# A change to a kernel

A Trainium2 kernel in Tile for eight cores. Each change is traced through the code before it is run; then its result is given, and at the end why.

## The inputs

From the reference program:

~~~python
D_MODEL = 1024
BATCH = 1
SEQ = 1024
DEPTH = 1
D_MIX = D_MODEL
GDN_HEADS = 4
GDN_DK = 128
GDN_DV = 128
MLSTM_HEADS = 4
MLSTM_DK = 128
MLSTM_DV = 128
N_DIR = 2
CONV_K = 5
CHUNK = 64
PEER_HEADS = 8
PEER_NKEYS = 128
PEER_N = PEER_NKEYS * PEER_NKEYS
PEER_DKEY = 256
PEER_TOPK = 16
PEER_BLOCK = 128
EPS = 1e-6
GDN_QK = GDN_HEADS * GDN_DK
GDN_V = GDN_HEADS * GDN_DV
ML_QK = MLSTM_HEADS * MLSTM_DK
ML_V = MLSTM_HEADS * MLSTM_DV
SPLIT_SIZES = (GDN_QK, GDN_QK, GDN_V, GDN_V, N_DIR * GDN_HEADS, N_DIR * GDN_HEADS,
               ML_QK, ML_QK, ML_V, ML_V, N_DIR * MLSTM_HEADS, N_DIR * MLSTM_HEADS)
D_IN = sum(SPLIT_SIZES)
kernel_name = "hybrid_gdn_mlstm_peer_block"
_drawn_inputs = setup_float32
def setup_float32(seed: int = 0) -> dict:
    key = jax.random.key(0)
    ks = jax.random.split(key, 20)
    f32 = jnp.float32
    nrm = lambda k, shp, sc: jax.random.normal(k, shp, f32) * sc
    dt = jnp.exp(jax.random.uniform(ks[5], (DEPTH, N_DIR, GDN_HEADS), f32,
                                    np.log(1e-3).astype(np.float32), np.log(1e-1).astype(np.float32)))
    return {
        "x": nrm(ks[0], (BATCH, SEQ, D_MODEL), 1.0),
        "norm1_g": 1.0 + nrm(ks[1], (DEPTH, D_MODEL), 0.02),
        "w_in": nrm(ks[2], (DEPTH, D_MODEL, D_IN), D_MODEL ** -0.5),
        "conv_w": nrm(ks[3], (DEPTH, 2 * GDN_QK + GDN_V, CONV_K), CONV_K ** -0.5),
        "gdn_a_log": jnp.log(jax.random.uniform(ks[4], (DEPTH, N_DIR, GDN_HEADS), f32, 1.0, 16.0)),
        "gdn_dt_bias": jnp.log(jnp.expm1(dt)),
        "gdn_norm_g": 1.0 + nrm(ks[6], (DEPTH, GDN_DV), 0.02),
        "mlstm_i_bias": nrm(ks[7], (DEPTH, N_DIR, MLSTM_HEADS), 0.1),
        "mlstm_f_bias": jax.random.uniform(ks[8], (DEPTH, N_DIR, MLSTM_HEADS), f32, 3.0, 6.0),
        "mlstm_norm_g": 1.0 + nrm(ks[9], (DEPTH, ML_V), 0.02),
        "w_out": nrm(ks[10], (DEPTH, D_MIX, D_MODEL), D_MIX ** -0.5),
        "norm2_g": 1.0 + nrm(ks[11], (DEPTH, D_MODEL), 0.02),
        "peer_wq": nrm(ks[12], (DEPTH, D_MODEL, PEER_HEADS * PEER_DKEY), D_MODEL ** -0.5),
        "peer_keys": nrm(ks[13], (DEPTH, PEER_HEADS, 2, PEER_NKEYS, PEER_DKEY // 2), (PEER_DKEY // 2) ** -0.5),
        "peer_u": nrm(ks[14], (DEPTH, PEER_N, D_MODEL), D_MODEL ** -0.5),
        "peer_v": nrm(ks[15], (DEPTH, PEER_N, D_MODEL), PEER_HEADS ** -0.5),
        "normf_g": 1.0 + nrm(ks[16], (D_MODEL,), 0.02),
    }
def setup_float32(seed=0):
    import zlib
    import numpy as np
    out = dict(_drawn_inputs(seed))
    spreads = {}
    factors = {'gdn_norm_g': 35.623,
     'mlstm_i_bias': 7.752,
     'mlstm_norm_g': 41.871,
     'normf_g': 23.404,
     'norm2_g': 16.866}
    for name, (base, spread) in spreads.items():
        noise = np.random.default_rng([zlib.crc32(name.encode()), seed]).standard_normal(out[name].shape)
        drawn = base * np.exp(spread * noise) if base else spread * noise
        out[name] = __import__('jax').numpy.asarray(drawn.astype(out[name].dtype))
    for name, factor in factors.items():
        out[name] = (out[name] * factor).astype(out[name].dtype)
    return out
def setup_inputs():
    return {k: jnp.asarray(v).astype(jnp.bfloat16) for k, v in setup_float32(0).items()}
~~~

## The kernel

This version passes the check below. Parts that the changes do not touch are left out, as marked.

~~~python
import numpy as np
import concourse.bass as bass
import concourse.tile as tile
from concourse import mybir
from concourse.kernels.custom_comms.mesh import tile_mesh_allgather_device, tile_mesh_alltoall_device
dt = mybir.dt
F32, F16, BF, I32 = dt.float32, dt.float16, dt.bfloat16, dt.int32
ALU = mybir.AluOpType
ACT = mybir.ActivationFunctionType
AX = mybir.AxisListType
GROUPS = [list(range(8))]
ALL = ("core_a", "core_b", "hbm")
EPS = 1e-6
# ... lines 14 to 16 left out
def _consts():
# ... lines 18 to 48 left out
    ci = np.concatenate([np.tile(i[None, :], (128, 1)), np.tile(np.array(codes)[None, :], (128, 1))], 1).astype(np.int32)
    return c16, c32, perm, core, ci
def kernel(tc, ins, outs):
    nc = tc.nc
    T, V, S, G, Y = nc.tensor, nc.vector, nc.scalar, nc.gpsimd, nc.sync
# ... lines 54 to 62 left out
    def bc(ap, n):
        return ap.unsqueeze(2).to_broadcast([ap.shape[0], ap.shape[1], n])
    def bcm(ap, n):
        return ap.unsqueeze(1).to_broadcast([ap.shape[0], n, ap.shape[1]])
    v8 = lambda ap: ap.rearrange("p (a b) -> p a b", a=8)
    def dbg(name, ap):
        if DBG is not None:
            DBG(nc, name, ap)
    win = ins["w_in"][0].rearrange("(k p) c -> p k c", p=128)
    x = ins["x"][0]
    cpool = tc.alloc_tile_pool(name="cst", bufs=1)
# ... lines 74 to 77 left out
    ci = cpool.tile([128, 178], I32, name="ci")
    id16, J16, m_bd, m_o16, m_o32, m_o64, m_sl, m_iu, iota = (c16[:, 128 * n : 128 * n + 128] for n in range(9))
    id32, tri32, one32 = (c32[:, 128 * n : 128 * n + 128] for n in range(3))
# ... lines 81 to 86 left out
    rs16 = cpool.tile([128, 1], F32, name="rs16")
    lnq = cpool.tile([128, 1], F32, name="lnq")
    V.memset(lnq[:], float(-0.5 * np.log(128.0)))
    big = tc.alloc_tile_pool(name="big", bufs=1)
    UT = big.tile([128, 8, 2048], BF, name="UT")
# ... lines 92 to 98 left out
    def P1():
        return ps.tile([128, 512], F32, tag="b1", name="b1", bufs=5)
    def P16():
        return ps.tile([128, 1024], F16, tag="b1", name="b1h", bufs=5)
    def Q1():
        return ps.tile([128, 512], F32, tag="bg", name="bg", bufs=3)
# ... lines 105 to 107 left out
    HS = [slice(0, 512), slice(512, 1024)]
    with tc.block(name="front", schedule_with_timeline_sim=True):
        Y.dma_start(out=perm[:], in_=permd[bass.ds(dd, 1), :, :].rearrange("a p f -> (a p) f"))
# ... lines 111 to 123 left out
        S.dma_start(out=g1T[:], in_=ins["norm1_g"][0].rearrange("(k p) -> p k", p=128), allow_slow_non_contiguous=True)
        S.dma_start(out=core[:], in_=cored[bass.ds(pid, 1), :, :].rearrange("a p f -> (a p) f"))
        Y.dma_start(out=Wgt[:, :, 0:16], in_=win[:, :, 2048:2064])
        Y.dma_start(out=Wgt[:, :, 16:32], in_=win[:, :, 4112:4128])
# ... lines 128 to 133 left out
        Y.dma_start(out=c16[:], in_=c16d[:, :])
# ... lines 135 to 140 left out
        Y.dma_start(out=c32[:], in_=c32d[:, :])
# ... lines 142 to 144 left out
        Y.dma_start(out=xo[:], in_=x[bass.ds(pid * 128, 128), :])
        Wz8 = big.tile([128, 8, 512], BF, name="Wz0", tag="sc")
        Y.dma_start(out=Wz8[:], in_=win[:, :, 1536:2048])
        Wz9 = [pA.tile([128, 4, 512], BF, name=f"Wz1{hf}", tag=f"z{hf}") for hf in range(2)]
        for hf in range(2):
# ... lines 150 to 153 left out
        Y.dma_start(out=ngr[:, 0:128], in_=ins["gdn_norm_g"][0].partition_broadcast(128))
        Y.dma_start(out=ngr[:, 128:640], in_=ins["mlstm_norm_g"][0].partition_broadcast(128))
        G.tensor_scalar(ngb[:], ngr, 128.0**0.5, None, op0=ALU.mult)
        Y.dma_start(out=ci[:], in_=cid[:, :])
        Y.dma_start_transpose(out=keysT[:].rearrange("p a b -> p (a b)").unsqueeze(1), in_=ins["peer_keys"][0].rearrange("h q k d -> (h q k) d"))
# ... lines 159 to 162 left out
        def rsqrt(out, in_, scale, tmpname, bias=None):
# ... lines 164 to 169 left out
        def rsq(out, in_, e):
            S.activation(out, in_, ACT.Ln, bias=e)
            S.activation(out, out, ACT.Exp, scale=-0.5)
# ... lines 173 to 304 left out
        def decay(n):
            h4 = slice(n * 4, n * 4 + 4)
            pgb = P1()
            for b in range(4):
                for i in range(2):
                    T.matmul(pgb[:, b * 128 : b * 128 + 128], lhsT=ghl[:, i, n * 4 + b : n * 4 + b + 1].to_broadcast([128, 128]), rhs=m_iu, start=i == 0, stop=i == 1)
            dif = pw.tile([128, 4, 128], F32, name="dif", tag="dif")
            V.tensor_tensor(dif[:], v4(pgb[:]), bc(gcum[:, h4], 128), op=ALU.subtract)
# ... lines 313 to 315 left out
            for b in range(4):
                S.activation(Dm[:, n * 4 + b, :], dif[:, b, :], ACT.Exp, scale=-1.0, bias=lnb[:, n * 4 + b : n * 4 + b + 1])
            V.tensor_tensor(Dm[:, h4, :], Dm[:, h4, :], bcm(m_sl, 4), op=ALU.mult)
            S.activation(GQ[:, h4, 128:256], v4(pgb[:]), ACT.Exp)
            S.activation(DT[:, h4, :], dmn[:], ACT.Exp)
            G.tensor_tensor(DT[:, h4, :], DT[:, h4, :], bcm(m_iu, 4), op=ALU.mult)
        def colexp():
            S.activation(eg[:], gcum, ACT.Exp)
            S.activation(gt[:], gl, ACT.Exp)
            V.tensor_tensor(egl[:], gl, gcum, op=ALU.subtract)
            S.activation(egl[:], egl[:], ACT.Exp)
            V.tensor_tensor(nbe[:], nbeta[:], eg[:], op=ALU.mult)
            G.tensor_tensor(GQ[:, :, 0:128], bcm(id16, 8), bc(gt[:], 128), op=ALU.mult)
# ... lines 329 to 339 left out
        Mb = big.tile([128, 1024], F32, name="Mb", tag="x2")
        enm = pA.tile([128, 8], F32, name="enm")
        avd = dpool.tile([8, 128], F32, name="avd")
        def runmax():
            V.memset(pre[:], 0.0)
            V.tensor_tensor_scan(pre[:, 1:9], cs[:, 24:32], cs[:, 24:32], 0.0, op0=ALU.add, op1=ALU.bypass)
            V.tensor_tensor(Fc[:], cs[:, 16:24], pre[:, 0:8], op=ALU.add)
            V.tensor_tensor(av[:], zg[:, :, 2], Fc[:], op=ALU.subtract)
            pa = P1()
            T.transpose(pa[0:8, 0:128], av[:], id32)
# ... lines 350 to 352 left out
        def runmax2():
# ... lines 354 to 356 left out
            pm = Q1()
            for b in range(8):
                T.matmul(pm[:, b : b + 1], lhsT=Mb[0:1, b * 128 : b * 128 + 128], rhs=one32[0:1, 0:1], start=True, stop=True)
            V.tensor_tensor(enm[:], Fc[:], pm[:, 0:8], op=ALU.add)
            S.activation(enm[:], enm[:], ACT.Exp, scale=-1.0)
        Pm = [pA.tile([128, (8 - j) * 128], F16, name=f"Pm{j}") for j in range(8)]
        def decays(j0, n):
            for j in range(j0, j0 + n):
                w = (8 - j) * 128
                S.activation(Pm[j][:, 0:w], Mb[:, j * 128 :], ACT.Exp, scale=-1.0, bias=av[:, j : j + 1])
                G.affine_select(Pm[j][:, 0:128], Pm[j][:, 0:128], pattern=[[1, 128]], compare_op=ALU.is_ge, fill=0.0, base=0, channel_multiplier=-1)
        def qk(hf):
            kT, qT = cvs[1], cvs[0]
            pq = Q1()
            for b in range(4):
                sl = slice((hf * 4 + b) * 128, (hf * 4 + b) * 128 + 128)
                T.matmul(pq[:, b * 128 : b * 128 + 128], lhsT=kT[:, sl], rhs=qT[:, sl], start=True, stop=True)
            h4 = slice(hf * 4, hf * 4 + 4)
            V.tensor_tensor(QK[:, h4, :], v4(pq[:]), DT[:, h4, :], op=ALU.mult)
            G.tensor_tensor(GQ[:, h4, 128:256], v4(qT[:, HS[hf]]), GQ[:, h4, 128:256], op=ALU.mult)
        def ktok():
            ptk = Q16()
            for b in range(8):
                T.transpose(ptk[:, b * 128 : b * 128 + 128], cvs[1][:, b * 128 : b * 128 + 128], id16)
            ktv = pw.tile([128, 8, 128], F16, name="ktv", tag="xn")
            S.copy(ktv[:], v8(ptk[:]))
            G.tensor_tensor(VK[:, :, 128:256], ktv[:], bc(nbe[:], 128), op=ALU.mult)
            G.tensor_tensor(kd[:], ktv[:], bc(egl[:], 128), op=ALU.mult)
        def vtok():
            ptv = Q16()
            for b in range(8):
                T.transpose(ptv[:, b * 128 : b * 128 + 128], cvs[2][:, b * 128 : b * 128 + 128], id16)
            ktv = pw.tile([128, 8, 128], F16, name="ktv", tag="xn")
            S.copy(ktv[:], v8(ptv[:]))
            G.tensor_tensor(VK[:, :, 0:128], ktv[:], bc(beta[:], 128), op=ALU.mult)
        def mproj(g, n):
            p = proj(Q1, g, n)
            if g == 3:
                S.copy(mq[:, HS[n]], p[:])
            else:
                S.mul(mk[:, HS[n]], p[:], 128.0**-0.5)
        hos = {}
        def own_h():
            jk = pw.tile([128, 1024], BF, name="jk", tag="dif")
            xon = pw.tile([128, 1024], F16, name="xn", tag="xn")
            S.activation(jk[:], xo[:], ACT.Square, accum_out=ss[:, 8:9])
            rsqrt(rs[:, 8:9], ss[:, 8:9], 1.0 / 1024, "rt1")
            V.tensor_scalar(xon[:], xo[:], rs[:, 8:9], None, op0=ALU.mult)
            hos["n"] = xon
        def own_t():
            xon = hos["n"]
            pt = Q16()
            for k in range(8):
                T.transpose(pt[:, k * 128 : k * 128 + 128], xon[:, k * 128 : k * 128 + 128], id16)
            hoT = pw.tile([128, 8, 128], F16, name="hoT", tag="xn")
            V.tensor_tensor(hoT[:], v8(pt[:]), bc(g1T[:], 128), op=ALU.mult)
            hos["t"] = hoT
        def bg_qv():
            taps(0)
            projpad(Q1, 0, 0)
            yield
            projpad(Q1, 0, 1)
# ... lines 419 to 422 left out
            convsilu(Q1, 0, 0)
            yield
            projpad(Q1, 2, 0)
            yield
            convsilu(Q1, 0, 1)
            yield
            projpad(Q1, 2, 1)
            yield
            l2n(Q1, 0, 0)
            mproj(4, 0)
            yield
            l2n(Q1, 0, 1)
            runmax2()
            yield
            convsilu(Q1, 2, 0)
# ... lines 438 to 442 left out
            convsilu(Q1, 2, 1)
# ... lines 444 to 453 left out
        def bg_ml():
            own_t()
            hoT = hos["t"]
            yield
            decays(0, 2)
            def gzmm(n):
                p = Q1()
                for k in range(8):
                    T.matmul(p[:], lhsT=hoT[:, k, :], rhs=Wz8[:, k, :] if n == 0 else Wz9[k // 4][:, k % 4, :], start=k == 0, stop=k == 7)
                t = pw.tile([128, 512], F32, name="gzt", tag="se")
                S.activation(t[:], p[:], ACT.Exp, scale=-1.0)
                S.activation(t[:], t[:], ACT.Ln, bias=1.0)
                S.activation(t[:], t[:], ACT.Exp, scale=-1.0)
                return p, t
            def gzev(n, p, t):
                gv = gz[:, n, :, :]
                if n == 0:
                    V.tensor_tensor(t[:], p[:], t[:], op=ALU.mult)
                    G.tensor_tensor(gv, v4(t[:]), bcm(ngb[:, 0:128], 4), op=ALU.mult)
                else:
                    V.tensor_tensor(gv, v4(t[:]), v4(ngb[:, 128:640]), op=ALU.mult)
            def pmm(j):
                w = (8 - j) * 128
                r = []
                for c0 in range(0, w, 512):
                    cw_ = min(512, w - c0)
                    pq = Q1()
                    T.matmul(pq[:, 0:cw_], lhsT=mk[:, j * 128 : j * 128 + 128], rhs=mq[:, j * 128 + c0 : j * 128 + c0 + cw_], start=True, stop=True)
                    V.tensor_tensor(Pm[j][:, c0 : c0 + cw_], pq[:, 0:cw_], Pm[j][:, c0 : c0 + cw_], op=ALU.mult)
            def pvo(b0, n):
                po = Q1()
                for b in range(b0, b0 + n):
                    o = (b - b0) * 129
                    for j in range(b + 1):
                        T.matmul(po[:, o : o + 129], lhsT=Pm[j][:, (b - j) * 128 : (b - j) * 128 + 128], rhs=va[:, j, :], start=j == 0, stop=j == b)
                dn = pw.tile([128, 3], F32, name="dn", tag="dn")
                d = po[:, 0 : n * 129].rearrange("p (a b) -> p a b", b=129)[:, :, 128]
                V.scalar_tensor_tensor(dn[:, 0:n], d, -1.0, enm[:, b0 : b0 + n], op0=ALU.mult, op1=ALU.max)
                V.tensor_tensor(dn[:, 0:n], d, dn[:, 0:n], op=ALU.max)
                V.reciprocal(dn[:, 0:n], dn[:, 0:n])
                for b in range(b0, b0 + n):
                    o = (b - b0) * 129
                    S.activation(Y1[:, bass.ds(dd * (7 - 2 * b) + b, 1), 128:256], po[:, o : o + 128].unsqueeze(1), ACT.Copy, scale=dn[:, b - b0 : b - b0 + 1])
            g0 = gzmm(0)
# ... lines 498 to 501 left out
            gzev(0, *g0)
            pmm(1)
            decays(4, 1)
            yield
            pmm(2)
            decays(5, 1)
            yield
            pvo(0, 3)
            yield
            pmm(3)
            decays(6, 2)
            yield
            pmm(4)
            yield
            pmm(5)
            yield
            pvo(3, 3)
            yield
            pmm(6)
            pmm(7)
# ... lines 522 to 528 stand in the diff
                self.q = [g() for g in gens]
            def fill(self, n=1):
                while n and self.q:
                    try:
                        next(self.q[0])
                        n -= 1
                    except StopIteration:
                        self.q.pop(0)
            def until(self, left):
                while len(self.q) > left:
                    self.fill()
        bg = Bg(bg_qv, bg_ml)
        fill = bg.fill
        taps(1)
        projpad(P1, 1, 0)
        projpad(P1, 1, 1)
        fill()
        convsilu(P1, 1, 0)
        cumul()
        fill()
        convsilu(P1, 1, 1)
        l2n(P1, 1, 0)
        decay(0)
        fill()
        l2n(P1, 1, 1)
# ... lines 554 to 557 left out
        NT = pA.tile([128, 8, 128], F16, name="NT")
# ... lines 559 to 561 left out
        NN = pA.tile([128, 2, 8, 128], F16, name="NN")
        No = [NN[:, 0], NN[:, 1], No2[:]]
        for hf in range(2):
            h4 = slice(hf * 4, hf * 4 + 4)
            pk = P1()
            for b in range(4):
                sl = slice((hf * 4 + b) * 128, (hf * 4 + b) * 128 + 128)
                T.matmul(pk[:, b * 128 : b * 128 + 128], lhsT=kT[:, sl], rhs=kT[:, sl], start=True, stop=True)
            V.tensor_tensor(N[:, h4, :], v4(pk[:]), Dm[:, h4, :], op=ALU.mult)
            fill()
            ptn = P16()
            for b in range(4):
                T.transpose(ptn[:, b * 128 : b * 128 + 128], N[:, hf * 4 + b, :], id16)
            V.tensor_copy(NT[:, h4, :], v4(ptn[:, 0:512]))
            V.tensor_tensor(Pa[:, h4, :], N[:, h4, :], bcm(m_bd, 4), op=ALU.mult)
            V.tensor_tensor(PaT[:, h4, :], NT[:, h4, :], bcm(m_bd, 4), op=ALU.mult)
            V.tensor_tensor(TT[:, h4, :], PaT[:, h4, :], bcm(id16, 4), op=ALU.add)
            for i, m in enumerate([m_o16, m_o32, m_o64]):
                G.tensor_tensor(No[i][:, h4, :], NT[:, h4, :], bcm(m, 4), op=ALU.mult)
        def mm4(hf, lhs, rhs):
            p = P1()
            for b in range(4):
                T.matmul(p[:, b * 128 : b * 128 + 128], lhsT=lhs[:, hf * 4 + b, :], rhs=rhs[:, hf * 4 + b, :], start=True, stop=True)
            return v4(p[:])
        for lv in range(3):
            for hf in range(2):
                h4 = slice(hf * 4, hf * 4 + 4)
                a = mm4(hf, PaT, Pa)
                if lv < 2:
                    b_ = mm4(hf, Pa, PaT)
                S.copy(Pa[:, h4, :], a)
                if lv < 2:
                    V.tensor_copy(PaT[:, h4, :], b_)
                fill()
            for hf in range(2):
                h4 = slice(hf * 4, hf * 4 + 4)
                b_ = mm4(hf, Pa, TT)
                V.tensor_tensor(TT[:, h4, :], b_, TT[:, h4, :], op=ALU.add)
                if hf:
                    fill()
        for hf in range(2):
            h4 = slice(hf * 4, hf * 4 + 4)
            ptn = P16()
            for b in range(4):
                T.transpose(ptn[:, b * 128 : b * 128 + 128], TT[:, hf * 4 + b, :], id16)
            V.tensor_copy(Tm[:, h4, :], v4(ptn[:, 0:512]))
        for lv in range(3):
            for hf in range(2):
                h4 = slice(hf * 4, hf * 4 + 4)
                a = mm4(hf, No[lv], Tm)
                (S.copy if hf else V.tensor_copy)(Z[:, h4, :], a)
            fill(2)
            for hf in range(2):
                h4 = slice(hf * 4, hf * 4 + 4)
                if lv < 2:
                    a = mm4(hf, TT, Z)
                b_ = mm4(hf, Z, TT)
                if lv < 2:
                    V.tensor_tensor(Tm[:, h4, :], a, Tm[:, h4, :], op=ALU.add)
                V.tensor_tensor(TT[:, h4, :], b_, TT[:, h4, :], op=ALU.add)
            fill(2)
        dbg("TT", TT[:])
        bg.until(1)
        St = pA.tile([128, 8, 128], F16, name="St", tag="NT")
        UN = pA.tile([128, 8, 256], F16, name="UN", tag="PP")
        MA = pA.tile([128, 8, 256], F16, name="MA", tag="NN")
        v2 = lambda ap: ap.rearrange("p (a b) -> p a b", a=2)
        for i in range(4):
            p = P1()
            for b in (2 * i, 2 * i + 1):
                T.matmul(p[:, b % 2 * 256 : b % 2 * 256 + 256], lhsT=TT[:, b, :], rhs=VK[:, b, :], start=True, stop=True)
            (V.tensor_copy if i % 2 else S.copy)(UN[:, 2 * i : 2 * i + 2, :], v2(p[:]))
        for i in range(4):
            p = P1()
            for b in (2 * i, 2 * i + 1):
                o = b % 2 * 256
                T.matmul(p[:, o : o + 128], lhsT=UN[:, b, 128:256], rhs=kd[:, b, :], start=True, stop=True)
                T.matmul(p[:, o + 128 : o + 256], lhsT=UN[:, b, 128:256], rhs=QK[:, b, :], start=True, stop=True)
            V.tensor_tensor(MA[:, 2 * i : 2 * i + 2, :], v2(p[:]), GQ[:, 2 * i : 2 * i + 2, :], op=ALU.add)
        for b in range(8):
            if b < 7:
# ... lines 643 to 649 stand in the diff
            if b:
                T.matmul(po[:, 0:128], lhsT=MA[:, b, 128:256], rhs=St[:, b, :], start=False, stop=True)
# ... lines 652 to 657 stand in the diff
        wo = []
        for m in range(8):
            wo.append(pA.tile([128, 1024], BF, name=f"wo{m}", tag=f"W{m}" if m < 6 else f"pp{m - 6}"))
            Y.dma_start(out=wo[m][:], in_=ins["w_out"][0][m * 128 : m * 128 + 128, :])
        wqA = pA.tile([128, 4, 2048], BF, name="wqA", tag="y")
        wqs = [wqA[:, k, :] for k in range(4)]
        for k in range(4):
            Y.dma_start(out=wqs[k], in_=ins["peer_wq"][0][k * 128 : k * 128 + 128, :])
        for k in range(4, 8):
            w = pA.tile([128, 2048], BF, name=f"wq{k}", tag=f"z{k - 4}" if k < 6 else f"f{k}")
            wqs.append(w[:])
            Y.dma_start(out=w[:], in_=ins["peer_wq"][0][k * 128 : k * 128 + 128, :])
        R1 = big.tile([128, 8, 256], F16, name="R1", tag="x2")
        tile_mesh_alltoall_device(tc, R1[:], Y1[:], replica_groups=GROUPS)
        R1v = R1[:].rearrange("p (h d) f -> p h d f", d=2)
        yss = pA.tile([128, 8], F32, name="yss")
        yr = pA.tile([128, 8], F32, name="yr")
        yy = pA.tile([128, 2, 8, 128], F16, name="yy", tag="NN")
        y16, yT = yy[:, 0], yy[:, 1]
        warm = Q1()
# ... lines 678 to 682 left out
        for n in range(2):
            py = P1()
            T.matmul(py[:], lhsT=id16, rhs=R1v[:, 2 * n : 2 * n + 2, 0, :], start=True, stop=False)
# ... lines 686 to 690 left out
        ysj = pw.tile([128, 128], BF, name="ysj", tag="ysj", bufs=1)
        def yzmul(n):
            V.tensor_tensor(yz[:, n], pys[n][:].rearrange("p (h x d) -> p h x d", h=2, x=2), gz[:, :, 2 * n : 2 * n + 2, :].rearrange("p x h d -> p h x d"), op=ALU.mult)
        S.activation(ysq[:], pys[0][:], ACT.Square)
        yzmul(1)
        yzmul(0)
        V.reduce_sum(yss[:, 0:4], v4(ysq[:]), axis=AX.X)
        for a in range(4):
            S.activation(ysj[:], pys[1][:, a * 128 : a * 128 + 128], ACT.Square, accum_out=yss[:, 4 + a : 5 + a])
        keep(3, yz[:, 0, 0, :])
        rsq(yr[:], yss[:], e128[:])
        keep(4, ysj[:])
        for n in range(2):
            pt = P16()
            m4 = slice(n * 4, n * 4 + 4)
            if n == 0:
                V.tensor_tensor(y16[:, m4, :], yz[:, n], bc(yr[:, m4], 128), op=ALU.mult)
            for a in range(4):
                if n:
                    S.mul(y16[:, 4 + a, :], yz[:, 1, a, :], yr[:, 4 + a : 5 + a])
                T.transpose(pt[:, a * 128 : a * 128 + 128], y16[:, n * 4 + a, :], id16)
            V.tensor_copy(yT[:, m4, :], v4(pt[:, 0:512]))
        x2 = big.tile([128, 1024], F32, name="x2", tag="x2")
        s2 = pA.tile([128, 4], F32, name="s2")
        jk2 = pA.tile([128, 1024], BF, name="jk2", tag="No2")
        pxs = [P1(), P1()]
        for m in range(4):
            for n in range(2):
                T.matmul(pxs[n][:], lhsT=yT[:, m, :], rhs=wo[(m % 2) * 4 + m // 2][:, HS[n]], start=m == 0, stop=False)
        for n in range(2):
            for m in range(4, 8):
                T.matmul(pxs[n][:], lhsT=yT[:, m, :], rhs=wo[(m % 2) * 4 + m // 2][:, HS[n]], start=False, stop=m == 7)
# ... lines 723 to 725 left out
        def hqt(n):
            pt = P16()
            for k in range(4):
                T.transpose(pt[:, k * 128 : k * 128 + 128], hq[:, (n * 4 + k) * 128 : (n * 4 + k) * 128 + 128], id16)
            S.copy(hqT[:, n * 4 : n * 4 + 4, :], v4(pt[:, 0:512]))
        def qmm(q, k0, k1):
            if k0 == 0:
                qp[q] = Q1()
# ... lines 734 to 736 left out
        for n in range(2):
            ns = HS[n]
            V.tensor_tensor(x2[:, ns], pxs[n][:], xo[:, ns], op=ALU.add)
            S.activation(jk2[:, ns], x2[:, ns], ACT.Square, accum_out=s2[:, n : n + 1])
            V.scalar_tensor_tensor(hq[:, ns], x2[:, ns], 1.0 / 16, g2b[:, ns], op0=ALU.mult, op1=ALU.mult)
            if n == 0:
                V.tensor_scalar(s2[:, 2:3], s2[:, 0:1], 1024 * EPS, None, op0=ALU.add)
# ... lines 744 to 746 left out
        dbg("x2", x2[:])
        rsq(s2[:, 3:4], s2[:, 1:2], s2[:, 2:3])
        dgr = pA.tile([128, 128], F16, name="dgr")
        V.tensor_scalar(dgr[:], id16, s2[:, 3:4], 512.0, op0=ALU.mult, op1=ALU.mult)
        V.tensor_scalar(rs16[:], s2[:, 3:4], 512.0, None, op0=ALU.mult)
        ph = [P1(), P1()]
# ... lines 753 to 755 left out
        h2all = big.tile([128, 2, 8, 512], F16, name="h2all", tag="hx")
        for a in range(2):
            for n in range(2):
                (S.copy if n else V.tensor_copy)(h2T[:, a, n * 4 : n * 4 + 4, :], v4(ph[n][:])[:, :, a * 64 : a * 64 + 64])
        with tc.collective(replica_groups=GROUPS, shared_outs=[h2all[:, 0], h2all[:, 1]], sems=2) as cc:
            for a in range(2):
                cc.remote_dma_broadcast_einops(h2all[:, a], h2T[:, a].rearrange("p k t -> p (k t)"), remote_sem=cc.sems[a], repeat="R p f -> S p R f")
            for a in range(2):
                cc.wait_inc(cc.sems[a], 16, acquire=[h2all[:, a]])
        hqt(1)
        sc = big.tile([128, 2048], F32, name="sc", tag="sc")
        def query(q):
# ... lines 768 to 770 left out
            S.copy(qy[:], v4(p[:]))
            return qy
        def score(q, qy):
            p = P1()
            for n in range(4):
                T.matmul(p[:, n * 128 : n * 128 + 128], lhsT=qy[:, n, :], rhs=keysT[:, q * 4 + n, :], start=True, stop=True)
            V.scalar_tensor_tensor(v4(sc[:, q * 512 : q * 512 + 512].bitcast(I32)), v4(p[:].bitcast(I32)), -128, bcm(ci[:, 0:128], 4), op0=ALU.bitwise_and, op1=ALU.bitwise_or)
        last = query(0)
        for q in range(1, 4):
            nxt = query(q)
            score(q - 1, last)
            last = nxt
        score(3, last)
        dbg("sc", sc[:])
    dpool.release()
    pw.release()
    pA.release()
    pB = tc.alloc_tile_pool(name="pB", bufs=1)
    pv_ = tc.alloc_tile_pool(name="pv", bufs=3)
    act = pB.tile([128, 4, 8, 16, 32], F16, name="act")
    Vs = pB.tile([128, 16, 1024], BF, name="Vs")
    Y.dma_start(out=Vs[:], in_=ins["peer_v"][0].rearrange("(j p) d -> p j d", p=128))
    gfb = pB.tile([128, 1024], BF, name="gfb")
    S.dma_start(out=gfb[:], in_=ins["normf_g"][:].partition_broadcast(128))
    imat = big.tile([128, 128, 16], F16, name="imat", tag="kt")
# ... lines 796 to 947 stand in the diff
        vphase(3, at(c2=lambda: tsum(2), c4=lambda: tail(2)))
        tsum(3)
        tail(3)
    pv_.release()
    pB.release()
    ps.release()
    big.release()
    cpool.release()
~~~

## The check

Each version is built for the chip and then run in the instruction-level simulator with its race detector on. The run must end, and the outputs must be finite and agree with the reference within bounds. A version can fail by a data race, a semaphore race, a deadlock, NaN or inf, wrong values, a read of memory that it has not written, or a refusal by the build. The simulator fills memory that was never written with NaN and refuses most reads of bytes that still belong to an earlier tile. Tile gives a tile its slot at its first write; tiles of one tag take their slots in the order in which the code first writes them, while other ready work may be reordered; a deadlock over slots is found when the kernel is built.

## Change 1, to the kernel above

~~~diff
--- before.py
+++ after.py
@@ -522,7 +522,7 @@
             yield
             pvo(6, 2)
             yield
-            gzev(1, *gzmm(1))
+            hos["g"] = lambda: gzev(1, *gzmm(1))
             yield
         class Bg:
             def __init__(self, *gens):
@@ -643,7 +643,7 @@
                 pS = P1()
                 T.matmul(pS[:, 0:128], lhsT=kd[:, b, :], rhs=UN[:, b, 0:128], start=True, stop=b == 0)
                 if b:
-                    T.matmul(pS[:, 0:128], lhsT=MA[:, b, 0:128], rhs=St[:, b, :], start=False, stop=True)
+                    lastS = T.matmul(pS[:, 0:128], lhsT=MA[:, b, 0:128], rhs=St[:, b, :], start=False, stop=True)
                 V.tensor_copy(St[:, b + 1, :], pS[:, 0:128])
             po = P1()
             T.matmul(po[:, 0:128], lhsT=QK[:, b, :], rhs=UN[:, b, 0:128], start=True, stop=b == 0)
@@ -652,6 +652,8 @@
             S.copy(Y1[:, bass.ds(dd * (7 - 2 * b) + b, 1), 0:128], po[:, 0:128].unsqueeze(1))
             fill(2)
         bg.until(0)
+        with tc.issue_after(lastS.ins):
+            hos["g"]()
         dbg("Y1", Y1[:])
         g2b = pA.tile([128, 1024], BF, name="g2b", tag="dg")
         Y.dma_start(out=g2b[:], in_=ins["norm2_g"][0].partition_broadcast(128))
@@ -796,152 +798,153 @@
     G.tensor_copy(imat[:], bc(iota, 16))
     St3 = big.tile([128, 8, 128], F16, name="St3", tag="h2T")
     G.memset(St3[:], 0.0)
-    def uphase(j, n):
-        p = P1()
-        for k in range(8):
-            T.matmul(p[:].rearrange("p (r t) -> p r t", r=8), lhsT=UT[:, k, j * 128 : j * 128 + 128], rhs=h2all[:, n, :, k * 64 : k * 64 + 64], start=k == 0, stop=k == 7)
-        return S.activation(act[:, 2 * n : 2 * n + 2, :, j, :].rearrange("p q r t -> p r q t"), p[:].rearrange("p (r q t) -> p r q t", r=8, q=2), ACT.Gelu)
-    s16 = pB.tile([128, 16, 16], F32, name="s16")
-    for g in range(16):
-        src = sc[:, g * 128 : g * 128 + 128]
-        V.max(out=s16[:, g, 0:8], in_=src)
-        sc2 = pv_.tile([128, 128], F32, name="sc2", tag="sc2", bufs=2)
-        V.match_replace(out=sc2[:], in_to_replace=s16[:, g, 0:8], in_values=src, imm_value=-3.0e38)
-        V.max(out=s16[:, g, 8:16], in_=sc2[:])
-    ii = pB.tile([128, 256], I32, name="ii")
-    V.tensor_scalar(ii[:], s16[:].rearrange("p a b -> p (a b)").bitcast(I32), 127, None, op0=ALU.bitwise_and)
-    idf = pB.tile([128, 8, 2, 16], F16, name="idf")
-    V.tensor_copy(idf[:].rearrange("p a b c -> p (a b c)"), ii[:])
-    CB = pB.tile([128, 8, 50], F32, name="CB")
-    sv = s16[:].rearrange("p (h q) k -> p h q k", q=2)
-    off = 0
-    for a in range(8):
-        nj = 16 // (a + 1)
-        V.tensor_tensor(CB[:, :, off : off + nj], sv[:, :, 0, a : a + 1].to_broadcast([128, 8, nj]), sv[:, :, 1, 0:nj], op=ALU.add)
-        off += nj
-    V.tensor_tensor(CB[:, :, 42:50], sv[:, :, 0, 8:16], sv[:, :, 1, 0:1].to_broadcast([128, 8, 8]), op=ALU.add)
-    CBi = CB[:].bitcast(I32)
-    V.scalar_tensor_tensor(CBi, CBi, -256, bcm(ci[:, 128:178], 8), op0=ALU.bitwise_and, op1=ALU.bitwise_or)
-    best = pB.tile([128, 8, 16], F32, name="best")
-    for h in range(8):
-        V.max(out=best[:, h, 0:8], in_=CB[:, h, :])
-        cb2 = pv_.tile([128, 50], F32, name="cb2", tag="cb2")
-        V.match_replace(out=cb2[:], in_to_replace=best[:, h, 0:8], in_values=CB[:, h, :], imm_value=-3.0e38)
-        V.max(out=best[:, h, 8:16], in_=cb2[:])
-    bi = best[:].rearrange("p a b -> p (a b)").bitcast(I32)
-    IJ = pB.tile([128, 3, 128], F32, name="IJ")
-    gate = IJ[:, 2, :].rearrange("p (a b) -> p a b", a=8)
-    V.tensor_tensor(gate, best[:], best[:, :, 0:1].to_broadcast([128, 8, 16]), op=ALU.subtract)
-    S.activation(gate, gate, ACT.Exp, scale=rs16[:])
-    zs = pB.tile([128, 8], F32, name="zs")
-    V.reduce_sum(zs[:], gate, axis=AX.X)
-    V.reciprocal(zs[:], zs[:])
-    V.tensor_tensor(gate, gate, bc(zs[:], 16), op=ALU.mult)
-    cI = pB.tile([128, 2, 128], I32, name="cI")
-    V.tensor_scalar(cI[:, 0, :], bi, 4, 15, op0=ALU.logical_shift_right, op1=ALU.bitwise_and)
-    V.tensor_scalar(cI[:, 1, :], bi, 15, None, op0=ALU.bitwise_and)
-    cF = pB.tile([128, 2, 128], F16, name="cF")
-    V.tensor_copy(cF[:], cI[:])
-    for q in range(2):
-        for hf in range(2):
-            E = V if q == 0 else G
-            eq = pB.tile([128, 64, 16], F16, name=f"eq{q}", tag="eq")
-            V.tensor_tensor(eq[:], bc(cF[:, q, hf * 64 : hf * 64 + 64], 16), bcm(iota[:, 0:16], 64), op=ALU.is_equal)
-            e4 = eq[:].rearrange("p (h k) i -> p h k i", h=4)
-            E.tensor_tensor(e4, e4, idf[:, hf * 4 : hf * 4 + 4, q, :].unsqueeze(2).to_broadcast([128, 4, 16, 16]), op=ALU.mult)
-            V.reduce_sum(IJ[:, q, hf * 64 : hf * 64 + 64], eq[:], axis=AX.X)
-    dbg("IJ", IJ[:])
-    IJT = pB.tile([128, 3, 128], F16, name="IJT")
-    Gs, Gr = {}, {}
-    def ijt():
-        ptj = Q1()
-        for q in range(3):
-            T.transpose(ptj[:, q * 128 : q * 128 + 128], IJ[:, q, :], id32)
-        V.tensor_copy(IJT[:].rearrange("p a b -> p (a b)"), ptj[:, 0:384])
-    def gbatch(m):
-        q, hf = m // 2, m % 2
-        tsl = slice(m * 16, m * 16 + 16)
-        if hf == 0:
-            Gs[q] = pv_.tile([128, 128, 32], F16, name="Gs", tag="Gs", bufs=2)
-        A = pv_.tile([128, 128, 16], F16, name="A", tag="A", bufs=2)
-        B = pv_.tile([128, 128, 16], F16, name="B", tag="B", bufs=2)
-        V.tensor_tensor(A[:], imat[:], bcm(IJT[:, 0, tsl], 128), op=ALU.is_equal)
-        V.tensor_tensor(A[:], A[:], bcm(IJT[:, 2, tsl], 128), op=ALU.mult)
-        V.tensor_tensor(B[:], imat[:], bcm(IJT[:, 1, tsl], 128), op=ALU.is_equal)
-        for t4 in range(4):
-            pgt = Q1()
-            for tt in range(4):
-                T.matmul(pgt[:, tt * 128 : tt * 128 + 128], lhsT=B[:, :, t4 * 4 + tt], rhs=A[:, :, t4 * 4 + tt], start=True, stop=True)
-            o = hf * 16 + t4 * 4
-            (V.tensor_copy if t4 == 3 and m < 5 else S.copy)(Gs[q][:, :, o : o + 4].rearrange("p i t -> p t i"), pgt[:].rearrange("p (t i) -> p t i", t=4))
-        if hf == 1:
-            Gr[q] = pB.tile([128, 8, 512], F16, name="Gr", tag="gr", bufs=3)
-            tile_mesh_alltoall_device(tc, Gr[q][:], Gs[q][:].rearrange("p (s i) t -> p s (i t)", s=8), replica_groups=GROUPS)
-    def gmul(q, lo, hi):
-        a = act[:, q, :, lo:hi, :].rearrange("p r i t -> p r (i t)")
-        V.tensor_tensor(a, a, Gr[q][:, :, lo * 32 : hi * 32], op=ALU.mult)
-    Pr = {}
-    def vphase(q, fill):
-        Pp = pv_.tile([128, 8, 8, 32], F16, name="Pp", tag="Gs", bufs=2)
-        for c in range(8):
+    with tc.block(name="up", schedule_with_timeline_sim=True):
+        def uphase(j, n):
             p = P1()
-            for i in range(16):
-                T.matmul(p[:, 0:256].rearrange("p (r t) -> p r t", r=8), lhsT=Vs[:, i, c * 128 : c * 128 + 128], rhs=act[:, q, :, i, :], start=i == 0, stop=i == 15)
-            (S.copy if c % 2 or q < 2 else V.tensor_copy)(Pp[:, :, c, :], p[:, 0:256].rearrange("p (r t) -> p r t", r=8))
-            fill(c)
-        Pr[q] = pB.tile([128, 8, 256], F16, name="Pr", tag="gr", bufs=3)
-        tile_mesh_alltoall_device(tc, Pr[q][:], Pp[:].rearrange("p s c t -> p s (c t)"), replica_groups=GROUPS)
-    s3 = pB.tile([128, 4], F32, name="s3")
-    of = pB.tile([128, 1024], BF, name="of")
-    oall = big.tile([128, 8, 1024], BF, name="oall", tag="hx")
-    outv = outs[0][0].rearrange("(r p) f -> p r f", p=128)
-    def tsum(q):
-        sl = slice(q * 32, q * 32 + 32)
-        if q == 3:
-            p = Q1()
-            for r in range(8):
-                T.matmul(p[:, 0:256], lhsT=id16, rhs=Pr[q][:, r, :], start=r == 0, stop=r == 7)
-            V.tensor_copy(St3[:, :, sl], p[:, 0:256].rearrange("p (c t) -> p c t", c=8))
-        else:
-            sm = pv_.tile([128, 4, 256], F32, name="sm", tag="A", bufs=2)
-            V.tensor_tensor(sm[:], Pr[q][:, 0:4, :], Pr[q][:, 4:8, :], op=ALU.add)
-            V.tensor_tensor(sm[:, 0:2, :], sm[:, 0:2, :], sm[:, 2:4, :], op=ALU.add)
-            V.tensor_tensor(St3[:, :, sl], sm[:, 0, :].rearrange("p (c t) -> p c t", c=8), sm[:, 1, :].rearrange("p (c t) -> p c t", c=8), op=ALU.add)
-    def tail(q):
-        sl = slice(q * 32, q * 32 + 32)
-        for n in range(2):
-            po = Q1()
-            for c in range(4):
-                T.matmul(po[:, c * 128 : c * 128 + 128], lhsT=St3[:, n * 4 + c, :], rhs=id16, start=True, stop=True)
-            V.tensor_tensor(x2[sl, HS[n]], x2[sl, HS[n]], po[sl, :], op=ALU.add)
-            S.activation(of[sl, HS[n]], x2[sl, HS[n]], ACT.Square, accum_out=s3[sl, n : n + 1])
-        V.tensor_scalar(s3[sl, 2:3], s3[sl, 0:1], 1024 * EPS, None, op0=ALU.add)
-        V.tensor_tensor(x2[sl, HS[1]], x2[sl, HS[1]], gfb[sl, HS[1]], op=ALU.mult)
-        rsq(s3[sl, 3:4], s3[sl, 1:2], s3[sl, 2:3])
-        V.tensor_scalar(s3[sl, 3:4], s3[sl, 3:4], 32.0, None, op0=ALU.mult)
-        S.mul(of[sl, HS[1]], x2[sl, HS[1]], s3[sl, 3:4])
-        V.tensor_tensor(x2[sl, HS[0]], x2[sl, HS[0]], gfb[sl, HS[0]], op=ALU.mult)
-        V.tensor_scalar(of[sl, HS[0]], x2[sl, HS[0]], s3[sl, 3:4], None, op0=ALU.mult)
-        tile_mesh_allgather_device(tc, oall[sl, :, :], of[sl, :], "R P F -> S P R F", replica_groups=GROUPS)
-        Y.dma_start(out=outv[sl, :, :], in_=oall[sl, :, :])
-    for j in range(4):
-        uphase(j, 0)
-    for j in range(16):
-        lastg = uphase(j, 1)
-        if 4 <= j + 4 < 16:
-            uphase(j + 4, 0)
-        if j == 5:
-            ijt()
-        if j == 15:
-            gmul(0, 0, 14)
-        if 6 <= j < 14:
-            gbatch(j - 6)
-    with tc.issue_after(lastg.ins):
-        S.preload_act_table_set("natural_log_exp_and_others")
+            for k in range(8):
+                T.matmul(p[:].rearrange("p (r t) -> p r t", r=8), lhsT=UT[:, k, j * 128 : j * 128 + 128], rhs=h2all[:, n, :, k * 64 : k * 64 + 64], start=k == 0, stop=k == 7)
+            return S.activation(act[:, 2 * n : 2 * n + 2, :, j, :].rearrange("p q r t -> p r q t"), p[:].rearrange("p (r q t) -> p r q t", r=8, q=2), ACT.Gelu)
+        s16 = pB.tile([128, 16, 16], F32, name="s16")
+        for g in range(16):
+            src = sc[:, g * 128 : g * 128 + 128]
+            V.max(out=s16[:, g, 0:8], in_=src)
+            sc2 = pv_.tile([128, 128], F32, name="sc2", tag="sc2", bufs=2)
+            V.match_replace(out=sc2[:], in_to_replace=s16[:, g, 0:8], in_values=src, imm_value=-3.0e38)
+            V.max(out=s16[:, g, 8:16], in_=sc2[:])
+        ii = pB.tile([128, 256], I32, name="ii")
+        V.tensor_scalar(ii[:], s16[:].rearrange("p a b -> p (a b)").bitcast(I32), 127, None, op0=ALU.bitwise_and)
+        idf = pB.tile([128, 8, 2, 16], F16, name="idf")
+        V.tensor_copy(idf[:].rearrange("p a b c -> p (a b c)"), ii[:])
+        CB = pB.tile([128, 8, 50], F32, name="CB")
+        sv = s16[:].rearrange("p (h q) k -> p h q k", q=2)
+        off = 0
+        for a in range(8):
+            nj = 16 // (a + 1)
+            V.tensor_tensor(CB[:, :, off : off + nj], sv[:, :, 0, a : a + 1].to_broadcast([128, 8, nj]), sv[:, :, 1, 0:nj], op=ALU.add)
+            off += nj
+        V.tensor_tensor(CB[:, :, 42:50], sv[:, :, 0, 8:16], sv[:, :, 1, 0:1].to_broadcast([128, 8, 8]), op=ALU.add)
+        CBi = CB[:].bitcast(I32)
+        V.scalar_tensor_tensor(CBi, CBi, -256, bcm(ci[:, 128:178], 8), op0=ALU.bitwise_and, op1=ALU.bitwise_or)
+        best = pB.tile([128, 8, 16], F32, name="best")
+        for h in range(8):
+            V.max(out=best[:, h, 0:8], in_=CB[:, h, :])
+            cb2 = pv_.tile([128, 50], F32, name="cb2", tag="cb2")
+            V.match_replace(out=cb2[:], in_to_replace=best[:, h, 0:8], in_values=CB[:, h, :], imm_value=-3.0e38)
+            V.max(out=best[:, h, 8:16], in_=cb2[:])
+        bi = best[:].rearrange("p a b -> p (a b)").bitcast(I32)
+        IJ = pB.tile([128, 3, 128], F32, name="IJ")
+        gate = IJ[:, 2, :].rearrange("p (a b) -> p a b", a=8)
+        V.tensor_tensor(gate, best[:], best[:, :, 0:1].to_broadcast([128, 8, 16]), op=ALU.subtract)
+        S.activation(gate, gate, ACT.Exp, scale=rs16[:])
+        zs = pB.tile([128, 8], F32, name="zs")
+        V.reduce_sum(zs[:], gate, axis=AX.X)
+        V.reciprocal(zs[:], zs[:])
+        V.tensor_tensor(gate, gate, bc(zs[:], 16), op=ALU.mult)
+        cI = pB.tile([128, 2, 128], I32, name="cI")
+        V.tensor_scalar(cI[:, 0, :], bi, 4, 15, op0=ALU.logical_shift_right, op1=ALU.bitwise_and)
+        V.tensor_scalar(cI[:, 1, :], bi, 15, None, op0=ALU.bitwise_and)
+        cF = pB.tile([128, 2, 128], F16, name="cF")
+        V.tensor_copy(cF[:], cI[:])
+        for q in range(2):
+            for hf in range(2):
+                E = V if q == 0 else G
+                eq = pB.tile([128, 64, 16], F16, name=f"eq{q}", tag="eq")
+                V.tensor_tensor(eq[:], bc(cF[:, q, hf * 64 : hf * 64 + 64], 16), bcm(iota[:, 0:16], 64), op=ALU.is_equal)
+                e4 = eq[:].rearrange("p (h k) i -> p h k i", h=4)
+                E.tensor_tensor(e4, e4, idf[:, hf * 4 : hf * 4 + 4, q, :].unsqueeze(2).to_broadcast([128, 4, 16, 16]), op=ALU.mult)
+                V.reduce_sum(IJ[:, q, hf * 64 : hf * 64 + 64], eq[:], axis=AX.X)
+        dbg("IJ", IJ[:])
+        IJT = pB.tile([128, 3, 128], F16, name="IJT")
+        Gs, Gr = {}, {}
+        def ijt():
+            ptj = Q1()
+            for q in range(3):
+                T.transpose(ptj[:, q * 128 : q * 128 + 128], IJ[:, q, :], id32)
+            V.tensor_copy(IJT[:].rearrange("p a b -> p (a b)"), ptj[:, 0:384])
+        def gbatch(m):
+            q, hf = m // 2, m % 2
+            tsl = slice(m * 16, m * 16 + 16)
+            if hf == 0:
+                Gs[q] = pv_.tile([128, 128, 32], F16, name="Gs", tag="Gs", bufs=2)
+            A = pv_.tile([128, 128, 16], F16, name="A", tag="A", bufs=2)
+            B = pv_.tile([128, 128, 16], F16, name="B", tag="B", bufs=2)
+            V.tensor_tensor(A[:], imat[:], bcm(IJT[:, 0, tsl], 128), op=ALU.is_equal)
+            V.tensor_tensor(A[:], A[:], bcm(IJT[:, 2, tsl], 128), op=ALU.mult)
+            V.tensor_tensor(B[:], imat[:], bcm(IJT[:, 1, tsl], 128), op=ALU.is_equal)
+            for t4 in range(4):
+                pgt = Q1()
+                for tt in range(4):
+                    T.matmul(pgt[:, tt * 128 : tt * 128 + 128], lhsT=B[:, :, t4 * 4 + tt], rhs=A[:, :, t4 * 4 + tt], start=True, stop=True)
+                o = hf * 16 + t4 * 4
+                (V.tensor_copy if t4 == 3 and m < 5 else S.copy)(Gs[q][:, :, o : o + 4].rearrange("p i t -> p t i"), pgt[:].rearrange("p (t i) -> p t i", t=4))
+            if hf == 1:
+                Gr[q] = pB.tile([128, 8, 512], F16, name="Gr", tag="gr", bufs=3)
+                tile_mesh_alltoall_device(tc, Gr[q][:], Gs[q][:].rearrange("p (s i) t -> p s (i t)", s=8), replica_groups=GROUPS)
+        def gmul(q, lo, hi):
+            a = act[:, q, :, lo:hi, :].rearrange("p r i t -> p r (i t)")
+            V.tensor_tensor(a, a, Gr[q][:, :, lo * 32 : hi * 32], op=ALU.mult)
+        Pr = {}
+        def vphase(q, fill):
+            Pp = pv_.tile([128, 8, 8, 32], F16, name="Pp", tag="Gs", bufs=2)
+            for c in range(8):
+                p = P1()
+                for i in range(16):
+                    T.matmul(p[:, 0:256].rearrange("p (r t) -> p r t", r=8), lhsT=Vs[:, i, c * 128 : c * 128 + 128], rhs=act[:, q, :, i, :], start=i == 0, stop=i == 15)
+                (S.copy if c % 2 or q < 2 else V.tensor_copy)(Pp[:, :, c, :], p[:, 0:256].rearrange("p (r t) -> p r t", r=8))
+                fill(c)
+            Pr[q] = pB.tile([128, 8, 256], F16, name="Pr", tag="gr", bufs=3)
+            tile_mesh_alltoall_device(tc, Pr[q][:], Pp[:].rearrange("p s c t -> p s (c t)"), replica_groups=GROUPS)
+        s3 = pB.tile([128, 4], F32, name="s3")
+        of = pB.tile([128, 1024], BF, name="of")
+        oall = big.tile([128, 8, 1024], BF, name="oall", tag="hx")
+        outv = outs[0][0].rearrange("(r p) f -> p r f", p=128)
+        def tsum(q):
+            sl = slice(q * 32, q * 32 + 32)
+            if q == 3:
+                p = Q1()
+                for r in range(8):
+                    T.matmul(p[:, 0:256], lhsT=id16, rhs=Pr[q][:, r, :], start=r == 0, stop=r == 7)
+                V.tensor_copy(St3[:, :, sl], p[:, 0:256].rearrange("p (c t) -> p c t", c=8))
+            else:
+                sm = pv_.tile([128, 4, 256], F32, name="sm", tag="A", bufs=2)
+                V.tensor_tensor(sm[:], Pr[q][:, 0:4, :], Pr[q][:, 4:8, :], op=ALU.add)
+                V.tensor_tensor(sm[:, 0:2, :], sm[:, 0:2, :], sm[:, 2:4, :], op=ALU.add)
+                V.tensor_tensor(St3[:, :, sl], sm[:, 0, :].rearrange("p (c t) -> p c t", c=8), sm[:, 1, :].rearrange("p (c t) -> p c t", c=8), op=ALU.add)
+        def tail(q):
+            sl = slice(q * 32, q * 32 + 32)
+            for n in range(2):
+                po = Q1()
+                for c in range(4):
+                    T.matmul(po[:, c * 128 : c * 128 + 128], lhsT=St3[:, n * 4 + c, :], rhs=id16, start=True, stop=True)
+                V.tensor_tensor(x2[sl, HS[n]], x2[sl, HS[n]], po[sl, :], op=ALU.add)
+                S.activation(of[sl, HS[n]], x2[sl, HS[n]], ACT.Square, accum_out=s3[sl, n : n + 1])
+            V.tensor_scalar(s3[sl, 2:3], s3[sl, 0:1], 1024 * EPS, None, op0=ALU.add)
+            V.tensor_tensor(x2[sl, HS[1]], x2[sl, HS[1]], gfb[sl, HS[1]], op=ALU.mult)
+            rsq(s3[sl, 3:4], s3[sl, 1:2], s3[sl, 2:3])
+            V.tensor_scalar(s3[sl, 3:4], s3[sl, 3:4], 32.0, None, op0=ALU.mult)
+            S.mul(of[sl, HS[1]], x2[sl, HS[1]], s3[sl, 3:4])
+            V.tensor_tensor(x2[sl, HS[0]], x2[sl, HS[0]], gfb[sl, HS[0]], op=ALU.mult)
+            V.tensor_scalar(of[sl, HS[0]], x2[sl, HS[0]], s3[sl, 3:4], None, op0=ALU.mult)
+            tile_mesh_allgather_device(tc, oall[sl, :, :], of[sl, :], "R P F -> S P R F", replica_groups=GROUPS)
+            Y.dma_start(out=outv[sl, :, :], in_=oall[sl, :, :])
+        for j in range(4):
+            uphase(j, 0)
+        for j in range(16):
+            lastg = uphase(j, 1)
+            if 4 <= j + 4 < 16:
+                uphase(j + 4, 0)
+            if j == 5:
+                ijt()
+            if j == 15:
+                gmul(0, 0, 14)
+            if 6 <= j < 14:
+                gbatch(j - 6)
+        gmul(0, 14, 16)
+        with tc.issue_after(lastg.ins):
+            S.preload_act_table_set("natural_log_exp_and_others")
     def at(**kw):
         return lambda c: kw[f"c{c}"]() if f"c{c}" in kw else None
     with tc.manual_schedule(engines={mybir.EngineType.PE, mybir.EngineType.Activation, mybir.EngineType.DVE, mybir.EngineType.Pool}):
-        gmul(0, 14, 16)
         vphase(0, at(c2=lambda: gmul(1, 0, 16), c6=lambda: gmul(2, 0, 16)))
         vphase(1, at(c1=lambda: gmul(3, 0, 16), c4=lambda: tsum(0), c6=lambda: tail(0)))
         vphase(2, at(c2=lambda: tsum(1), c4=lambda: tail(1)))
~~~

### Trace

1. The diff, in order.
 - Hunk 1: `gzev(1, *gzmm(1))` at the end of `bg_ml` becomes a lambda in `hos["g"]`. Its later call touches `hoT` (tag `xn`), `Wz9` (tags `z0`, `z1`), one `Q1` bank, `t` (tag `se`), `ngb` and `gz[:, 1]`.
 - Hunk 2: the second `pS` matmul is bound to `lastS`.
 - Hunk 3: after `bg.until(0)` the lambda runs under `tc.issue_after(lastS.ins)`.
 - Hunk 4: everything from `uphase` to the table preload goes into `tc.block(name="up", schedule_with_timeline_sim=True)`. `gmul(0, 14, 16)` moves from the manual schedule to just before the preload. Tags involved include `b1`, `bg`, `sc2`, `cb2`, `eq`, `A`, `B`, `Gs`, `gr` and `hx`.

2. Is `hos["g"]` bound when it is called? `until(0)` runs `while len(self.q) > left: self.fill()`, and a generator leaves the list only on `StopIteration`. `bg_ml` therefore passes its assignment and its final `yield` before the loop stops. If the eight `fill(2)` calls drain it early, the assignment still came first. The lambda closes over `gzmm`, `gzev` and through them `hoT`, which is never rebound. The name is bound.

3. Is `lastS` bound, and to what? The assignment is under `if b < 7` and `if b`. b=0 skips it, b=1 sets it first, b=3 resets it, b=6 sets it last, b=7 does not enter. It is the PE matmul that adds into `pS` for `St[:, 7, :]`. The value is a builder return, used as `lastg.ins` is for an activation. The `start`/`stop` pair is unchanged: at b=6 the first matmul has `start=True, stop=False` and the second `start=False, stop=True`. Only the name is new.

4. Can the added edge make a cycle? `issue_after` adds a NoSync edge to `lastS` from each instruction traced on PE, here the eight matmuls of `gzmm(1)`. `lastS` needs `MA`, `St[:, 6, :]`, `kd`, `UN` and a `b1` bank. None of those comes from `gzev(1, *gzmm(1))`, whose products are `p`, `t` and `gz`. Slots: `bg` has three, and the `Q1` tile now comes after `pvo(6, 2)` and before `warm = Q1()`. Earlier `bg` tiles are read by `pmm` and `pvo` evacuations, which do not need the later tile. `b1` is a separate tag. No path leads back to `lastS`.

5. Do the operands survive the delay?
 - `hoT`: `own_t` allocates it after `bg_qv` has ended, since the queue serves `q[0]` until it stops. The printed `bg_ml` code and the b loop allocate no further `xn` tile. A later `xn` tile that takes its slot would in any case wait for release, which depends on all accessors, the traced matmuls included.
 - `Wz9`: for k=0 the matmul reads `Wz9[0][:, 0, :]`, for k=7 `Wz9[1][:, 3, :]`. Tags `z0` and `z1` are next taken by `wq4` and `wq5`, whose DMAs stand after the call in the code, so their first writes wait.
 - `t`: three ACT instructions work in place on the `se` tile after reading `p`, then VectorE writes `gz[:, 1]`. For n=1 `gzev` reads `t`, not `p`, as before.
 - `gz`: the consumer is `yzmul`, traced after the call for both n. The write precedes its reader in traced order, and the semaphore is generated from that.

6. PSUM hazards of the moved work: `p` is one fp32 `[128, 512]` tile, 2048 bytes, one bank. The eight matmuls have start at k=0 and stop at k=7, and the tile is not shared with another group. The Trainium skill's PSUM page says a `first_mm` matmul clears the bits of its whole bank; here that bank holds only this group. The ACT `Exp` read follows by tile dependency.

7. Scope in the new block: Python's `with` makes no scope, so `gmul`, `vphase`, `tsum`, `tail`, `Gr`, `act`, `s3` and `of` stay visible after it. `at` stays outside and precedes its use. The body text otherwise matches line for line. Pools `pB` and `pv_` open before the block and release after the manual schedule.

8. Can the block wait for a slot that only later code frees? Tag `gr` has three slots. `gbatch(1)`, `(3)`, `(5)`, `(7)` at j=7, 9, 11, 13 write `Gr[0]`, `Gr[1]`, `Gr[2]`, `Gr[3]`. The fourth needs `Gr[0]` released, so it needs both `gmul(0, 0, 14)` and `gmul(0, 14, 16)`. Both are now inside the block, the second by the move. Do they depend on `Gr[3]`? They need alltoall 0 and `act[:, 0]` for j=0..15. `act[:, 0]` comes from `uphase(j, 0)`, the last being `uphase(15, 0)` traced at j=11. None needs `Gr[3]`, so the slot frees inside the block.

9. Other tags there: `Gs` has two. `Gs[2]`, at `gbatch(4)`, needs alltoall 0 to have read `Gs[0]`; `Gs[3]` needs alltoall 1. `A` and `B` have two each: `gbatch(2)` needs the 16 matmuls of `gbatch(0)`. Those need `bg` banks, freed by the four copies per batch. `eq` has one and is a chain of multiply and `reduce_sum`. `Pp`, `Pr` and `sm` are first written after the block; `Pr[0]` needs `Gr[1]`, released by `gmul(1, 0, 16)` at c2, before its alltoall. No slot cycle.

10. Could reordering inside the block corrupt data? `gmul` writes `act` in place after the Gelu writes of the same ranges, and `vphase(0)` reads it later: i=0..13 from the first call, i=14, 15 from the second. The split at 14·32 = 448 and 16·32 = 512 covers `Gr[0]` once. Remote writes into the reused `gr` slot go through the same collective helper, with the release ordering of step 8. All cores run one program, so the alltoalls keep one common order. The helper's internals are left out.

11. Activation tables: `gate` uses Exp and `uphase` uses Gelu. The Trainium skill's ScalarE page warns that a function missing from the active set writes garbage without fault, and says a compiler back-end pass puts a load before each activation that needs one. The preload follows only `lastg`; another Gelu scheduled after it would still get its load, at a time cost.

12. Weighing: no new operand, shape or dtype appears, so nothing new can fail legality on that account. The riskiest access is the write of `Gr[3]` into the first `gr` slot inside a separately scheduled block; it is closed by `gmul(0, 14, 16)` standing in that block. The remaining doubt is the block scheduler with four collectives in it. The forecast is that the version passes.

Verdict before the run: it passes the check (chance of passing: 84 in 100).

### Result

The version passed the check.

## Why change 1 passed

A near version deadlocked:

~~~text
concourse.bass_interp.DeadlockException: Deadlock detected!
Tile Gr_2387 (needed by I-2389, InstRemoteDMABroadcastHostgenTriggerAnt from custom_comms/mesh.py::135) is waiting for a slot of tag 'gr' of pool 'pB' (bufs=3); all of that tag's slots are held by Gr_2089, Gr_2195, Gr_2301.
If the tiles on a line above must be live at the same time, raise bufs= for their tag or give some of them another tag.
Core 0, ins I-2392, InstRemoteDMABroadcastHostgenTriggerAnt from custom_comms/mesh.py::144 deadlocked waiting for instruction I-2389, InstRemoteDMABroadcastHostgenTriggerAnt from custom_comms/mesh.py::135 to complete in instruction I-2392
[cut]
~~~

From that version to this one:

~~~diff
--- before.py
+++ after.py
@@ -940,4 +940,5 @@
             if 6 <= j < 14:
                 gbatch(j - 6)
+        gmul(0, 14, 16)
         with tc.issue_after(lastg.ins):
             S.preload_act_table_set("natural_log_exp_and_others")
@@ -945,5 +946,4 @@
         return lambda c: kw[f"c{c}"]() if f"c{c}" in kw else None
     with tc.manual_schedule(engines={mybir.EngineType.PE, mybir.EngineType.Activation, mybir.EngineType.DVE, mybir.EngineType.Pool}):
-        gmul(0, 14, 16)
         vphase(0, at(c2=lambda: gmul(1, 0, 16), c6=lambda: gmul(2, 0, 16)))
         vphase(1, at(c1=lambda: gmul(3, 0, 16), c4=lambda: tsum(0), c6=lambda: tail(0)))
~~~

The fragile place is tag `gr` of pool `pB`, with `bufs=3`. Inside the new `up` block, `gbatch(1)`, `gbatch(3)`, `gbatch(5)` and `gbatch(7)` write `Gr[0]` to `Gr[3]`. The fourth tile therefore needs a slot while the block is being scheduled. A slot is freed only after every accessor of its tile, and `Gr[0]` is read by two calls: `gmul(0, 0, 14)` at `j == 15` and `gmul(0, 14, 16)`. This version has both inside the block. Neither reads `Gr[3]`; they need only `act[:, 0]` and the first alltoall, so the slot frees.

In the near version `gmul(0, 14, 16)` stood in the `manual_schedule` after the block. The message shows the effect: `Gr_2387` waits for a slot of `gr`, all held by `Gr_2089`, `Gr_2195` and `Gr_2301`. These are `Gr[3]` and `Gr[0]` to `Gr[2]`: only `gbatch` makes tiles named `Gr`, it makes four, and tiles of one tag are first written in code order. The last reader of the oldest tile lay beyond the block, which could not end without the fourth. In the kernel before the change the same call also stood in the manual schedule, but the gate batches were in no block of their own, so no block end separated them from it.

The rule is that, for a slot to be sure to free in time, every accessor of its tile, write or read, must lie within the block that needs it, or every one before that block. It comes from the code together with the message, not from a skill page.

On a chip. No chip run of this version is shown, and a pass in the simulator leaves that open.

The trace in hindsight. The forecast was right. Step 8 decided it: four `Gr` tiles against three slots, and both readers of `Gr[0]` inside the block. Step 9 holds when recounted: `Gs[2]` reuses the slot of `Gs[0]` and `Gs[3]` that of `Gs[1]`. Step 5 is inexact in one detail that does not affect the forecast: of the three ACT instructions on `t`, the first reads `p` and writes `t`, and only the other two work in place. Steps 10 and 11 rested partly on the collective helper and on where table loads fall, neither printed. The result settles for the simulator the doubt about four alltoalls in one scheduled block.

To carry over. When code is wrapped in its own scheduled block, count the tiles of each tag first written inside it or still in use there against `bufs`, and check that every accessor of the tile whose slot is reused, write or read, lies inside the block, or every one before it.
